# A change to a kernel

A Trainium2 kernel in raw Bass. Each change is traced through the code before it is run; then its result is given, and at the end why.

## The inputs

From the reference program:

~~~python
D_MODEL = 1024
BATCH = 1
SEQ = 256
DEPTH = 2
N_MIXERS = 2
N_RWKV_LAYERS = (DEPTH + 1) // 2
N_ATTN_LAYERS = DEPTH // 2
RMS_EPS = 1e-6
N_MOD = 6
RWKV_HEAD = 64
RWKV_HEADS = D_MODEL // RWKV_HEAD
D_DECAY_LORA = 64
D_AAA_LORA = 64
D_GATE_LORA = 128
RWKV_GN_EPS = 64e-5
N_DIRS = 2
N_SHIFT_MIX = 6
ATTN_GROUPS = ((128, 1), (512, 4), (2048, 16))
N_GROUPS = len(ATTN_GROUPS)
ATTN_HEADS = 8
ATTN_HEAD_DIM = D_MODEL // ATTN_HEADS
QKV_WIDTH = N_GROUPS * 3 * ATTN_HEADS * ATTN_HEAD_DIM
Q_BLOCK = 64
NEG_INF = -1e30
N_EXPERT_GROUPS = 4
EXPERTS_PER_GROUP = 8
TOP_K_INNER = 2
D_EXPERT = D_MODEL // 4
PLE_DIM = 256
HEAD_DIM = 64
DIFF_HEADS = 4
DSA_HEADS = 8
IDX_HEADS = 8
IDX_DIM = 64
TOPK_MAX = 256
N_GROUPS_2 = 4
TOP_K_IN_GROUP = 2
D_EXPERT_2 = 256
ROPE_THETA = 500000.0
ROT_DIM = HEAD_DIM // 4
Q_BLOCK_2 = 128
LN_EPS = 1e-5
NEG_INF_2 = -1e30
ALPHA = (2 * DEPTH) ** 0.25
BETA = (8 * DEPTH) ** -0.25
DIFF_WIDTH = DIFF_HEADS * 2 * HEAD_DIM
def setup_inputs(seed=0):
    out = dict(first_inputs(seed))
    for name, value in second_inputs(seed + 1).items():
        if name != "x":
            out[name + "_2"] = value
    return out
def setup_inputs(seed=0):
    import zlib
    import numpy as np
    out = dict(_drawn_inputs(seed))
    spreads = {}
    factors = {'norm_tm_g': 3.221,
     'rw_ln_w': 4.915,
     'rw_ln_b': 5.738,
     'moe_router_g_b': 4.126,
     'moe_router_e_b': 4.551,
     'diff_subln_g_2': 8.0,
     'ln1_g_2': 3.022,
     'ln1_b_2': 2.935,
     'b_route_group_2': 8.0,
     'b_route_expert_2': 6.328,
     'ln2_g_2': 3.303,
     'ln2_b_2': 3.112}
    for name, (base, spread) in spreads.items():
        noise = np.random.default_rng([zlib.crc32(name.encode()), seed]).standard_normal(out[name].shape)
        drawn = base * np.exp(spread * noise) if base else spread * noise
        out[name] = __import__('jax').numpy.asarray(drawn.astype(out[name].dtype))
    for name, factor in factors.items():
        out[name] = (out[name] * factor).astype(out[name].dtype)
    return out
~~~

## The kernel

This version passes the check below. Parts that the changes do not touch are left out, as marked.

~~~python
import math
from contextlib import ExitStack
import numpy as np
import concourse.bass as bass
from concourse import mybir
F32 = mybir.dt.float32
I32 = mybir.dt.int32
ALU = mybir.AluOpType
ACT = mybir.ActivationFunctionType
X = mybir.AxisListType.X
MUL, ADD, SUB, MAX = ALU.mult, ALU.add, ALU.subtract, ALU.max
P = 128
T, D = 256, 1024
TILES = T // P
K8 = D // P
DEPTH = 2
# ... lines 17 to 24 left out
HALF = 512
# ... lines 26 to 31 left out
EXPERTS = N_GROUPS * PER_GROUP
F = 256
ROUNDS, WIDE = 11, 4
CAP = P // WIDE
EX = (WIDE - 1) * ROUNDS
# ... lines 37 to 40 left out
W_IN_HALVES = [SEG["dq"], SEG["dk"], SEG["dv"], SEG["sq"], SEG["sk"], SEG["sv"]] + [SEG["ga"] + j * HALF for j in range(4)]
# ... lines 42 to 45 left out
ALPHA = (2 * DEPTH) ** 0.25
# ... lines 47 to 49 left out
        self.sem, self.base = sem, 0
# ... lines 51 to 54 left out
class Chain:
    def __init__(self, sem):
        self.sem, self.n = sem, 0
    def mark(self, ins):
        self.n += 1
        ins.then_inc(self.sem, 1)
    def link(self, eng, ins):
        self.mark(ins)
# ... lines 63 to 66 left out
    def take(self, n):
        assert self.at + n <= self.width, (self.at + n, self.width)
        v = self.buf[:, self.at:self.at + n]
        self.at += n
        return v
class Core:
    pass
def plan_streams(a):
# ... lines 75 to 80 left out
    def moe(layer, i, gate, up, down):
# ... lines 82 to 85 left out
        def first(q, ws=range(WIDE - 1)):
            for e, w in ((w * ROUNDS + q, w) for w in ws):
                if e < EXPERTS:
                    for half, v in enumerate((g, u)):
                        units.append(v[e])
                        tags.append((f"{'gu'[half]}{layer}", e))
                        places.append(("first", (WIDE - 1) * q + w, half))
        def second(q, ws=range(WIDE - 1)):
            for e, w in ((w * ROUNDS + q, w) for w in ws):
                if e < EXPERTS:
                    units.append(d[e])
                    tags.append((f"d{layer}", e))
                    places.append(("second", (WIDE - 1) * q + w, 0))
        first(0)
        first(1, (1, 2))
        second(1, (1, 2))
# ... lines 102 to 109 stand in the diff
    def conditions(i, spans):
        return jobs(a["ada_w"][i], [(j * D, D) for j in spans])
    def woven(name, main, i, places, each):
        side = conditions(i, LATER)
        units, tags = [], []
        for m, u in enumerate(main):
            units.append(u)
            tags.append((name, m))
# ... lines 118 to 123 left out
    for i in range(DEPTH):
# ... lines 125 to 139 left out
    for i in range(DEPTH):
        plan.append(("taken", SCRATCH))
        plan.append((f"win{i}", jobs(a["w_in_2"][i], [(SEG["iq"], SEG["ga"] - SEG["iq"])]) +
                     jobs(a["w_in_2"][i], [(c0, HALF) for c0 in W_IN_HALVES], per=4)))
# ... lines 144 to 149 left out
        units = moe(DEPTH + i, i, a["w_exp_gate_2"], a["w_exp_up_2"], a["w_exp_down_2"])
        plan += [(f"moe{DEPTH + i}", *(v[:6] for v in units)), ("hold", 0), (f"moe{DEPTH + i}", *(v[6:] for v in units))]
    return plan
def make_core(nc, ctx, a):
# ... lines 154 to 162 left out
    k.gate_row = sb("gate_rows", [P, 2, D])
# ... lines 164 to 169 left out
    k.ada_cols = sb("condition_columns", [P, DEPTH, 8, K8])
    k.desc = sb("descending", [P, PER_GROUP])
    k.places = sb("places", [P, PLACES])
    k.stat = sb("statistics", [P, 64])
    k.cos = sb("cos", [P, TILES, ROT // 2])
    k.sin = sb("sin", [P, TILES, ROT // 2])
    k.ps = ctx.enter_context(nc.psum_tensor("ps", [P, 8, HALF], F32))
# ... lines 177 to 179 left out
    k.used, k.used_second = sem("units_used"), sem("second_layers_used")
# ... lines 181 to 184 left out
        Signal(sem(n)) for n in ("small_landed", "early_landed", "router_landed", "stored"))
# ... lines 186 to 189 left out
        Signal(sem(n)) for n in ("ada_read", "ada_made", "ada_moved", "ada_rows", "lora_landed", "norm_ready", "ada_landed"))
# ... lines 191 to 193 left out
        Signal(sem(name)) for name in (
            "columns_moved", "rotated", "turned_in", "features_moved", "index_made", "index_moved", "units_scored",
            "units_scaled", "units_exp", "units_mixed", "units_turned", "units_moved", "units_valued", "units_out",
            "branch_ready"))
# ... lines 198 to 202 left out
    (k.slots_built, k.gated_built, k.taken, k.taken_act, k.taken_vec, k.turned, k.hidden_moved, k.gated_moved, k.silu_ready,
     k.hidden_ready, k.out_half, k.out_moved0, k.out_moved1) = (
        Signal(sem(name)) for name in (
            "slots_built", "gated_built", "tokens_taken", "taken_by_scalar", "taken_by_vector", "turned", "hidden_moved",
            "gated_moved", "silu_ready", "hidden_ready", "out_half", "out_moved0", "out_moved1"))
    (k.route_logits, k.route_turned, k.route_ranks, k.route_steps, k.route_exp, k.route_rows, k.route_constants,
     k.embed_turned, k.embed_ready, k.gates_ready) = (
        Signal(sem(name)) for name in (
            "route_logits", "route_turned", "route_ranks", "route_steps", "route_exponents", "route_rows", "route_constants",
            "embed_turned", "embed_ready", "gates_ready"))
    k.over_landed = [sem(f"overflow_landed{i}") for i in range(2 * DEPTH)]
    k.over_turn = [sem(f"overflow_turn{i}") for i in range(2 * DEPTH)]
# ... lines 215 to 222 left out
        Signal(sem(name)) for name in ("squares_ready", "bonus_ready", "variance_ready", "roots_ready",
                                       "output_ready"))
    k.plan, k.starts, k.stops, n = [], {}, [], 0
    k.slots, k.last, k.rounds, ring = [], [-1] * BESIDE.stop, [0] * BESIDE.stop, range(SLOTS)
    k.at, k.freed, k.turn = {}, [], {}
    for name, units, *tags in plan_streams(a):
# ... lines 229 to 242 left out
        def take(at, sem_, count):
            k.slots.append((at, k.last[at], k.rounds[at]))
            k.last[at] = len(k.slots) - 1
            k.rounds[at] += 1
            k.freed.append((sem_, count))
        if len(tags) == 2:
            layer = int(name[3:])
            if layer not in k.turn:
                age = lambda at: k.last[at]
                k.turn[layer] = (sorted(range(0, 8, 2), key=age) + [*BESIDE[0:4:2]],
                                 sorted(range(8, SLOTS), key=age) + [*BESIDE[4:]])
            for kind, m, half in tags[1]:
                if kind == "first":
                    take(k.turn[layer][0][m % 6] + half, k.used, start + 2 * m + half + 1)
                else:
                    take(k.turn[layer][1][m % 6], k.used_second, EXPERTS * layer + m + 1)
# ... lines 259 to 278 left out
def ahead(k, sp, end, most=None):
# ... lines 280 to 283 left out
    if most is not None:
# ... lines 285 to 299 left out
def project_tokens(k, pe, units, xT, rows, width, set_, per=2, ready=None, tile_done=None, tiles=(0, 1), release=None):
    halves = [(0, min(HALF, width))] + ([(HALF, width - HALF)] if width > HALF else [])
    for u in range(rows // per):
        landed(k, pe, units[u])
        if ready is not None:
            ready(u)
        w = unit(k, units[u], width, per)
        def product(kk, tile):
            s = per * u + kk
            for h, (c0, n) in enumerate(halves):
                mm = pe.matmul(k.ps[:, set_ * 4 + tile * 2 + h, 0:n], xT[:, s, tile * P:(tile + 1) * P],
                               w[:, kk, c0:c0 + n], start=(s == 0), stop=(s == rows - 1))
                if release is not None and (kk, tile, h) == (0, 0, 0) and release(u):
                    mm.then_inc(k.used, release(u))
            return mm
        if tile_done is None or u + 1 < rows // per:
# ... lines 316 to 325 left out
def project_features(k, pe, units, xT, rows, set_, ready=None, release=None):
    for u in range(rows // 2):
        landed(k, pe, units[u])
        if ready is not None:
            ready(u)
        w = unit(k, units[u], D)
        for kk in range(2):
            s = 2 * u + kk
            for m in range(K8):
# ... lines 335 to 337 left out
                if release is not None and (kk, m) == (0, 0) and release(u):
# ... lines 339 to 353 left out
        mm = pe.matmul(k.ps[:, bank_, m * K8 + s:m * K8 + s + 1], acc[:, s:D:K8], ones, start=True, stop=True)
    mm.then_inc(k.ada_made.sem, 1)
def condition_rows(k, pe, acc, bank_):
    ones = k.desc[:, PER_GROUP - 1:PER_GROUP].to_broadcast([P, P])
    for h in range(2):
        mm = pe.matmul(k.ps[:, bank_ + h, :], ones, acc[:, h * HALF:(h + 1) * HALF], start=True, stop=True)
    mm.then_inc(k.ada_made.sem, 1)
def condition_halves(k, pe, acc, bank_):
    ones = k.desc[:, PER_GROUP - 1:PER_GROUP].to_broadcast([P, 32])
    for h in range(2):
        mm = pe.matmul(k.ps[32 * h:32 * h + 32, bank_, :], ones, acc[:, h * HALF:(h + 1) * HALF], start=True, stop=True,
# ... lines 365 to 369 left out
def condition_out(k, link, vec, i, norm, bank_, m, spans):
    for n, j in enumerate(spans):
        src = k.mod[:, j, :] if bank_ is None else k.ps[:, bank_, (m + n) * K8:(m + n + 1) * K8]
# ... lines 373 to 376 left out
def load_gate_bias(k, eng, i, rows, landed_):
    for g in range(2):
        for h in range(2):
            c0, r = (3 * g + 2) * D + h * HALF, 32 * (2 * g + h)
            eng.dma_start(rows[r:r + 1, :], k.a["ada_b"][i:i + 1, c0:c0 + HALF]).then_inc(landed_.sem, 16)
def add_gate_bias(vec, link, acc, rows, g):
    for h in range(2):
        r, c = 32 * (2 * g + h), slice(h * HALF, (h + 1) * HALF)
# ... lines 385 to 408 left out
def opening_phase(k, b):
# ... lines 410 to 428 left out
    for i in range(DEPTH):
# ... lines 430 to 434 left out
    with k.nc.Block() as block:
# ... lines 436 to 442 left out
        def _(pool):
            link = lambda ins: k.pool_chain.link(pool, ins)
# ... lines 445 to 461 left out
        def _(pe):
# ... lines 463 to 469 left out
            for m in range(4, 8):
                landed(k, pe, n0 + m)
                w = unit(k, n0 + m, D)
                for kk in range(2):
                    s = 2 * (m - 4) + kk
                    for h in range(2):
                        r = 32 * (2 * kk + h)
                        mm = pe.matmul(k.ps[r:r + 32, 5, :], k.cond[:, s:s + 1].to_broadcast([P, 32]),
                                       w[:, kk, h * HALF:(h + 1) * HALF], start=(m == 4), stop=(m == 7),
# ... lines 479 to 483 left out
            for s in range(K8):
                for h in range(2):
                    mm = pe.matmul(k.ps[h * CH:(h + 1) * CH, 4, K8 + s:K8 + s + 1], accs[1][:, s:HALF:K8], pick[:, h:h + 1],
# ... lines 487 to 489 left out
        def _(vec):
            link = lambda ins: k.vec_chain.link(vec, ins)
# ... lines 492 to 527 left out
            link(vec.tensor_copy(accs[1][:, 0:HALF], k.ps[:, 5, :]))
# ... lines 529 to 544 left out
        def _(act):
            link = lambda ins: k.act_chain.link(act, ins)
# ... lines 547 to 589 left out
def to_features_phase(k, src, dst, rows, end, norm=None, loaded=0, first=None):
# ... lines 591 to 594 left out
    with k.nc.Block() as block:
# ... lines 596 to 599 left out
        def _(act):
            if norm is not None:
# ... lines 602 to 604 left out
            for s in range(shared, rows):
                t = k.ps[:, s // 2, (s % 2) * T:(s % 2 + 1) * T]
                if norm is None:
                    k.act_chain.mark(act.activation(dst[:, s, :], t, ACT.Copy))
# ... lines 609 to 613 left out
        def _(pe):
            if first is not None:
                condition_columns(k, pe, first[1], 4, 1)
            if norm is not None:
                keep_awake(k, pe, 6, 8 if first is not None else 19)
# ... lines 619 to 621 left out
            transposes(k, pe, src if norm is None else xn, rows, 0).then_inc(k.pe_done.sem, 1)
            if norm is not None:
                keep_awake(k, pe, 6, 7)
        @block.vector
        def _(vec):
            link = lambda ins: k.vec_chain.link(vec, ins)
            if norm is not None:
# ... lines 629 to 634 left out
                if first is not None:
# ... lines 636 to 643 left out
            for s in range(shared):
                t = k.ps[:, s // 2, (s % 2) * T:(s % 2 + 1) * T]
                if norm is None:
# ... lines 647 to 653 left out
    if first is not None:
        k.ada_made.close(2)
    if norm is not None:
        k.vec_done.close(2)
        k.act_done.close(1)
def residual_phase(k, name, xT, which, first=()):
    n0 = k.starts[name]
    with k.nc.Block() as block:
        @block.sync
        def _(sp):
            ahead(k, sp, n0 + 4 + 4 * len(first))
        @block.tensor
        def _(pe):
            project_tokens(k, pe, range(n0, n0 + 4), xT, K8, D, 0, tile_done=k.tile_done)
            if first:
                pe.wait_ge(k.used, n0 + 4)
            for m in range(4 * len(first)):
                pe.wait_ge(k.ada_read.sem, k.ada_read.at(m + 1))
                pe.sem_inc(k.used, 1)
                if m == 3:
                    condition_columns(k, pe, first[0], 4, 0)
                    keep_awake(k, pe, 6, 10)
            if not first:
                keep_awake(k, pe, 6, 11)
        @block.vector
        def _(vec):
            link = lambda ins: k.vec_chain.link(vec, ins)
            def conditions(units):
                for m in units if first else ():
# ... lines 683 to 695 left out
def v3(ap, a, n):
    return ap.rearrange("p (a n) -> p a n", a=a)
STAGES = tuple(2 ** s for s in range(1, int(math.log2(CH)) + 1))
FS = 256
# ... lines 700 to 752 left out
def rwkv_project_phase(k, b):
# ... lines 754 to 759 left out
    with k.nc.Block() as block:
# ... lines 761 to 768 left out
        def _(act):
# ... lines 770 to 772 left out
            for j, dst in enumerate((b.rT, b.kT, b.v)):
# ... lines 774 to 777 left out
                act.activation(dst, bank(k, 4 * (j % 2), 4).rearrange("p (t d) -> p t d", t=dst.shape[1]),
                               ACT.Copy).then_inc(k.act_done.sem, 1)
            act.wait_ge(k.ada_made.sem, k.ada_made.at(4))
            act.activation(k.gate_row[:, :, :], v3(bank(k, 4, 4), 2, D), ACT.Copy).then_inc(k.ada_moved.sem, 1)
# ... lines 782 to 784 left out
            act.activation(b.ta, k.ps[:, 1, 0:T], ACT.Copy).then_inc(k.act_done.sem, 1)
# ... lines 786 to 913 left out
def rwkv_jobs():
    place, made, moved, settled, turn = {}, [0, 0], [0, 0], {}, 0
# ... lines 916 to 934 left out
def rwkv_mix_phase(k, b):
# ... lines 936 to 956 left out
    extra = c.take(2 * TILES * FS)
# ... lines 958 to 998 left out
    with k.nc.Block() as block:
# ... lines 1000 to 1241 left out
        def _(act):
# ... lines 1243 to 1248 left out
            def move_bonus(n):
                job_made(act, "bonus", 0, n)
                act.activation(bonus[:, n % 3], job_bank("bonus", 0, n)[:, 0:16], ACT.Copy).then_inc(move_done("bonus", 0, n), 1)
# ... lines 1252 to 1258 left out
            def move_tokens(kind, z, n):
                job_made(act, kind, z, n)
                dst = {"at": aw[:, z, :, 0], "bt": lq[:, z, :, 2], "kt": ktok[:, z]}[kind]
                act.activation(dst.rearrange("p (q o) n -> p q o n", q=2),
                               job_bank(kind, z, n).rearrange("p (o q n) -> p q o n", q=2, n=CH),
                               ACT.Copy).then_inc(move_done(kind, z, n), 1)
            def move_inverse(z, n, i):
                products(act, z, n, at_inv(i))
                act.activation(inv[:, z].rearrange("p o n -> p (o n)"), k.ps[:, 4 * z + 1, :],
                               ACT.Copy).then_inc(k.inverse_ready[z].sem, 1)
# ... lines 1269 to 1271 left out
            def move_inverse_t(n, i):
                products(act, 1, n, at_invt(i))
                act.activation(invT[:, 1].rearrange("p o n -> p (o n)"), k.ps[:, 4, :],
                               ACT.Copy).then_inc(k.inverse_t_ready[1].sem, 1)
# ... lines 1276 to 1280 left out
            for n in range(NB):
# ... lines 1282 to 1318 left out
                for z in range(2):
                    products(act, z, n, MV)
                    act.activation(aw[:, z, :, 1], v3(k.ps[:, 4 * z + 2, :], 8, CH), ACT.Copy).then_inc(k.values_ready[z].sem, 1)
                for z in range(2):
                    products(act, z, n, W)
                    act.activation(wg[:, z, 4:8].rearrange("p o w n -> p (o w n)"), k.ps[:, 4 * z + 1, :],
                                   ACT.Copy).then_inc(k.solved_ready[z].sem, 1)
                for z in range(2):
# ... lines 1327 to 1330 left out
                    for par in range(2):
                        act.activation(y[:, z, par], k.ps[:, 4 * z + par, 0:256].rearrange("p (m t n) -> p m t n", m=2, t=TILES),
                                       ACT.Copy).then_inc(k.output_copied[z].sem, 1)
            finish_roots(NB - 1)
        @block.vector
        def _(vec):
            link = lambda ins: k.vec_chain.link(vec, ins)
# ... lines 1338 to 1386 left out
            def finish_squares(n):
                link(vec.tensor_tensor(extra, ysb, ysb, MUL))
            def finish_variances(n):
                link(vec.tensor_reduce(var, per_head(extra), X, ADD))
# ... lines 1391 to 1402 left out
            def finish_extra(n):
                job_moved(vec, "bonus", 0, n)
                for z in range(2):
                    mark(vec.tensor_tensor(extra.rearrange("p (z t h n) -> p z t h n", z=2, t=TILES, n=HN)[:, z],
# ... lines 1407 to 1410 left out
            def finish_sum(n):
                link(vec.tensor_tensor(ysb, ysb, extra, ADD))
            def finish_gates(n):
                for z in range(2):
                    job_made(vec, "gate", z, n)
                    vec.tensor_tensor(ysb[:, z * HALF:(z + 1) * HALF], ysb[:, z * HALF:(z + 1) * HALF], job_bank("gate", z, n),
# ... lines 1417 to 1545 left out
def router_loads(k, i):
# ... lines 1547 to 1550 left out
    if i < DEPTH:
# ... lines 1552 to 1557 left out
    else:
        j = i - DEPTH
# ... lines 1560 to 1564 left out
def load_router(k, eng, i):
    if i < 2 * DEPTH:
        for dst, src in router_loads(k, i):
            eng.dma_start(dst, src).then_inc(k.router_landed.sem, 16)
def route_parts(k, i, logits_at, ranks_at):
    a = k.a
    first = i < DEPTH
    NR = N_GROUPS + EXPERTS
    c = Carver(k.region, k.region_w)
    k.key, k.gate = (c.take(ROUNDS * TILES * WIDE).rearrange("p (q t w) -> p q t w", q=ROUNDS, t=TILES) for _ in range(2))
    k.over = v3(c.take(TILES * EXPERTS), EXPERTS, TILES)
    k.count = c.take(1).bitcast(I32)
    k.spare = v3(c.take(2 * ROUNDS), 2, ROUNDS).bitcast(I32)
    k.xm = c.take(TILES * D).rearrange("p (t s m) -> p t s m", t=TILES, s=K8)
    k.moe_end = c.at
    before, ones, weigh = (c.take(P) for _ in range(3))
# ... lines 1581 to 1584 left out
    largest, spare = c.take(ROUNDS), v3(c.take(2 * ROUNDS), 2, ROUNDS)
# ... lines 1586 to 1591 left out
    m0, mm, pg, m1, m2, ex, w1, w2 = (cols[:, j, :] for j in range(8))
# ... lines 1593 to 1614 left out
    def ranks(pe):
        pe.wait_ge(k.route_steps.sem, k.route_steps.at(3))
        pe.wait_ge(k.route_constants.sem, k.route_constants.at(1))
        if first:
# ... lines 1619 to 1624 left out
    def start_sums(pe):
        pe.wait_ge(k.route_steps.sem, k.route_steps.at(4))
        for b in range(4):
            pe.matmul(k.ps[:, b, :], k.ident[:, :] if first else weigh, k.x[:, b // 2, (b % 2) * HALF:(b % 2 + 1) * HALF],
                      start=True, stop=True)
    def copy_rows(act):
        for tile in range(TILES):
            k.act_chain.mark(act.activation(k.xm[:, tile], k.x[:, tile].rearrange("p (m s) -> p s m", s=K8), ACT.Copy))
        act.wait_ge(k.act_chain.sem, k.act_chain.n)
    def move_rows(act):
        act.wait_ge(k.route_turned.sem, k.route_turned.at(1))
        act.activation(k.xm.rearrange("p t s m -> p (t s m)"), bank(k, 4, 4), ACT.Copy).then_inc(k.route_rows.sem, 1)
# ... lines 1637 to 1641 left out
    def constants(pool):
        link = lambda ins: k.pool_chain.link(pool, ins)
        link(pool.memset(ones, 1.0))
        if not first:
# ... lines 1646 to 1653 left out
        link(pool.iota(order_.bitcast(I32), pattern=[[1, WIDE - 1], [0, ROUNDS]], base=0, channel_multiplier=0))
        for z in range(2):
            for w in range(WIDE - 1):
                for odd in range(2):
                    link(pool.memset(slots_of[:, z, w * ROUNDS + odd:(w + 1) * ROUNDS:2], float(k.turn[i][z][3 * odd + w])))
        pool.sem_inc(k.route_constants.sem, 1)
    def choose(vec):
        link = lambda ins: k.vec_chain.link(vec, ins)
# ... lines 1662 to 1681 left out
        link(vec.scalar_tensor_tensor(out=e2, in0=oh1, scalar=-BIG, in1=sel, op0=MUL, op1=ADD))
# ... lines 1683 to 1711 left out
        link(vec.scalar_tensor_tensor(out=above, in0=totals, scalar=float(WIDE), in1=order_, op0=MUL, op1=ADD))
        link(vec.tensor_reduce(largest, by_round(above), X, MAX))
        link(vec.tensor_tensor(by_round(pick), by_round(above),
                               largest.rearrange("p (q a) -> p q a", a=1).to_broadcast([P, ROUNDS, WIDE - 1]), ALU.is_equal))
# ... lines 1716 to 1722 left out
        link(vec.scalar_tensor_tensor(out=other, in0=other, scalar=float(CAP), in1=each(pick), op0=SUB, op1=MUL))
        link(vec.tensor_reduce(k.key[:, :, :, 0], by_round(other), X, ADD))
        link(vec.tensor_scalar(limit, pick, float(CAP), float(CAP), MUL, ADD))
# ... lines 1726 to 1731 left out
    def close():
# ... lines 1733 to 1735 left out
        if first:
# ... lines 1737 to 1822 left out
def experts_phase(k, i, extra=None):
    a = k.a
    j = i % DEPTH
    wg, wu, wd = ((a["moe_w_gate"], a["moe_w_up"], a["moe_w_down"]) if i < DEPTH else
                  (a["w_exp_gate_2"], a["w_exp_up_2"], a["w_exp_down_2"]))
    wg = wg[j].rearrange("g e (p k) f -> (g e) p (k f)", k=K8)
    wu = wu[j].rearrange("g e (p k) f -> (g e) p (k f)", k=K8)
    wd = wd[j].rearrange("g e (p r) n -> (g e) p (r n)", r=2)
# ... lines 1831 to 1839 stand in the diff
    c.at = KEPT
    over_w = v3(c.take(3 * SLOT), 3, SLOT)
    over_silu, over_hid, over_hidT = (v3(c.take(TILES * F), TILES, F) for _ in range(3))
    landed_, turn_ = k.over_landed[i], k.over_turn[i]
    OVER_STEPS = 7
    def experts_of(q):
        return [e for e in range(q, EXPERTS, ROUNDS)]
    def slot(kind, e, width=1):
# ... lines 1848 to 1854 left out
    seconds_used = lambda q: EXPERTS * i + min((WIDE - 1) * (q + 1), EXPERTS)
    def wait_pair(eng, sig, q):
        eng.wait_ge(sig.sem, sig.at(q + 1))
    def first_layer_done(eng, q):
        eng.wait_ge(k.used, firsts_used(q))
    def column(v, q):
        return v[:, q].rearrange("p t (w n) -> p t w n", n=1).to_broadcast([P, TILES, WIDE, CAP])
# ... lines 1862 to 1866 left out
    with k.nc.Block() as block:
# ... lines 1868 to 1878 left out
        def _(pe):
            def general(e):
# ... lines 1881 to 1894 left out
                mm.then_inc(turn_, 1)
                pe.wait_ge(turn_, OVER_STEPS * e + 7)
                w = v3(over_w[:, 2], 2, D)
                for r in range(2):
                    for tile in range(TILES):
                        for h in range(2):
                            mm = pe.matmul(k.ps[:, 2 * tile + h, :], over_hidT[:, r, tile * P:(tile + 1) * P],
                                           w[:, r, h * HALF:(h + 1) * HALF], start=False, stop=True, skip_group_check=True)
# ... lines 1903 to 1908 stand in the diff
                                       slots[:, tile].rearrange("p w n -> p (w n)"), start=(tile == 0), stop=(tile == 1))
                    if s % 4 == 3:
                        mm.then_inc(k.taken.sem, 1)
            def taken_out(q):
                wait_pair(pe, k.taken_act, q)
                wait_pair(pe, k.taken_vec, q)
            def turn(q, hidden, slots_):
                if hidden:
                    wait_pair(pe, k.hidden_ready, q)
                    for r in range(2):
                        mm = pe.transpose(k.ps[:, 7, r * P:(r + 1) * P], hid[:, r:F:2], k.ident[:, :])
                if slots_:
                    wait_pair(pe, k.gated_built, q + 1)
                    if q >= 0:
                        wait_pair(pe, k.gated_moved, q)
                    for tile in range(TILES):
                        mm = pe.transpose(k.ps[:, 7, T + tile * P:T + (tile + 1) * P],
                                          gated[:, tile].rearrange("p w n -> p (w n)"), k.ident[:, :])
                mm.then_inc(k.turned.sem, 1)
            numbered = k.store[:, 0:BESIDE.stop * SLOT].rearrange("p (m x) -> p m x", x=SLOT)
            spare = {}
            def first_layer(q):
                spare[q] = [pe.value_load(k.spare[0:1, z, q:q + 1], min_val=0, max_val=BESIDE.stop - 2 + z) for z in range(2)]
                taken_out(q)
                if q:
                    wait_pair(pe, k.hidden_ready, q - 1)
                wait_slots(pe, "gu", q)
                es = experts_of(q)
                for s in range(K8):
                    for w in range(WIDE):
                        both = (numbered[:, bass.ds(spare[q][0], 2)] if w == 0 else
                                v3(slot("g", es[min(w, len(es)) - 1], 2), 2, SLOT))
                        mm = pe.matmul(v3(k.ps[w * CAP:(w + 1) * CAP, 6, :], 2, F), xe[:, q % 2, s, w],
                                       both[:, :, s * F:(s + 1) * F], start=(s == 0), stop=(s == K8 - 1), skip_group_check=True)
                mm.then_inc(k.used, 2 * len(es))
            def second_layer(q):
                wait_pair(pe, k.hidden_moved, q)
# ... lines 1946 to 1952 stand in the diff
                    for r in range(2):
# ... lines 1954 to 1960 stand in the diff
                        mm.then_inc(k.out_half.sem, 1)
                mm.then_inc(k.used_second, len(es))
            def scatter(q):
# ... lines 1964 to 1984 stand in the diff
        def _(act):
            def general(e):
                act.wait_ge(turn_, OVER_STEPS * e + 2)
                act.activation(over_silu, v3(k.ps[:, 4, :], TILES, F), ACT.Silu).then_inc(turn_, 1)
# ... lines 1989 to 2003 stand in the diff
            def general(e):
                vec.wait_ge(turn_, OVER_STEPS * e + 3)
                vec.tensor_tensor(over_hid, v3(k.ps[:, 5, :], TILES, F), over_silu, MUL).then_inc(turn_, 1)
                vec.wait_ge(turn_, OVER_STEPS * e + 4)
                gate = k.over[:, bass.ds(e, 1)].rearrange("p a (t n) -> p (a t) n", n=1)
                if i < DEPTH:
                    down = v3(over_w[:, 2], 2, D)
                    vec.tensor_tensor(down, down, k.gate_row[:, 1:2, :].to_broadcast([P, 2, D]), MUL)
                vec.tensor_tensor(over_hid, over_hid, gate.to_broadcast([P, TILES, F]), MUL).then_inc(turn_, 1)
                vec.wait_ge(turn_, OVER_STEPS * e + 6)
                vec.tensor_copy(over_hidT, v3(k.ps[:, 6, :], 2, T)).then_inc(turn_, 1)
                vec.wait_ge(turn_, OVER_STEPS * e + 8)
            def build(q):
                ids = k.places[:, 0:CAP].rearrange("p (a b n) -> p a b n", a=1, b=1).to_broadcast([P, TILES, WIDE, CAP])
                if q:
                    wait_pair(vec, k.turned, q - 1)
                vec.tensor_tensor(slots, ids, column(k.key, q), ALU.is_equal).then_inc(k.slots_built.sem, 1)
                wait_pair(vec, k.slots_built, q)
                vec.tensor_tensor(gated, slots, column(k.gate, q), MUL).then_inc(k.gated_built.sem, 1)
            def move_gated(q):
                wait_pair(vec, k.turned, q)
                vec.tensor_copy(gatedT[:, q % 2], k.ps[:, 7, T:2 * T]).then_inc(k.gated_moved.sem, 1)
# ... lines 2026 to 2031 stand in the diff
            build(1)
            for q in range(ROUNDS):
                wait_pair(vec, k.silu_ready, q)
# ... lines 2035 to 2055 stand in the diff
    for sig in (k.slots_built, k.gated_built, k.hidden_moved, k.gated_moved,
                k.silu_ready, k.hidden_ready, k.out_half, k.out_moved0, k.out_moved1):
        sig.close(ROUNDS)
    k.taken.close(2 * ROUNDS)
    k.taken_act.close(ROUNDS)
    k.taken_vec.close(ROUNDS)
    k.turned.close(ROUNDS + 1)
def moe_sums_phase(k):
    with k.nc.Block() as block:
# ... lines 2065 to 2068 left out
        def _(act):
            k.act_chain.link(act, act.activation(k.x[:, 1], bank(k, 2, 2), ACT.Copy))
def qkv_phase(k, b):
    qkv, ada = ([k.at[name, m] for m in range(n)] for name, n in (("qkv", 36), ("ada1", 16)))
    accs = (k.gate_row[:, 0], k.gate_row[:, 1]) * 2
# ... lines 2074 to 2078 left out
    gate_bias = c.take(HALF)
# ... lines 2080 to 2083 left out
    halves = m.take(HALF)
    apart = b.away[:, len(GROUPS) - 1]
    with k.nc.Block() as block:
# ... lines 2087 to 2093 left out
        def _(vec):
            link = lambda ins: k.vec_chain.link(vec, ins)
# ... lines 2096 to 2116 left out
            for step, m in enumerate(COLUMNS + ROWS):
# ... lines 2118 to 2125 left out
                else:
                    link(vec.tensor_copy(k.gate_row[:, step - 2], bank(k, 0 if step == 2 else 4, 2)))
# ... lines 2128 to 2158 left out
        def _(act):
            load_gate_bias(k, act, 1, gate_bias, k.lora_landed)
            for n, (g, j) in enumerate(jobs):
# ... lines 2162 to 2164 left out
                act.activation(dst, v3(src, dst.shape[1], dst.shape[2]), ACT.Copy,
# ... lines 2166 to 2174 left out
def dilated_phase(k, b):
# ... lines 2176 to 2186 left out
    with k.nc.Block() as block:
        @block.tensor
        def _(pe):
# ... lines 2190 to 2195 left out
            def turned(h):
# ... lines 2197 to 2219 left out
            for h in range(AH):
                turned(h)
# ... lines 2222 to 2226 left out
        def _(act):
# ... lines 2228 to 2234 left out
            for h in range(AH):
                if h:
                    act.wait_ge(k.values_made.sem, k.values_made.at(h))
                for tile in range(TILES):
                    act.wait_ge(k.probs_turned[tile].sem, k.probs_turned[tile].at(h + 1))
                    k.act_chain.mark(act.activation(pT[:, 0:2, tile], v3(bank(k, 5 + tile), 2, T), ACT.Copy))
                k.act_chain.link(act, act.activation(pT[:, 2], v3(bank(k, 7), TILES, T), ACT.Copy))
# ... lines 2242 to 2245 left out
        def _(vec):
            link = lambda ins: k.vec_chain.link(vec, ins)
# ... lines 2248 to 2274 left out
def norm_columns(k, i):
    a = k.a
    return {DEPTH - 1: (a["final_g"],), DEPTH: (a["ln2_g_2"][0], a["ln2_b_2"][0])}.get(i, ())
# ... lines 2278 to 2290 left out
def move_normed_act(k, act, n, bank0):
    act.wait_ge(k.columns_landed.sem, k.columns_landed.at(16 * n))
    act.wait_ge(k.pe_done.sem, k.pe_done.at(1))
    for s in range(K8 // 2, K8):
        t = k.ps[:, bank0 + s // 2, (s % 2) * T:(s % 2 + 1) * T]
        if n == 2:
            ins = act.activation(k.xT[:, s, :], t, ACT.Identity, scale=k.scale_col[:, 0, s:s + 1], bias=k.scale_col[:, 1, s:s + 1])
        else:
            ins = act.activation(k.xT[:, s, :], t, ACT.Copy, scale=k.scale_col[:, 0, s:s + 1])
        k.act_chain.mark(ins)
    act.wait_ge(k.act_chain.sem, k.act_chain.n)
def move_normed_vec(k, vec, n, bank0):
    vec.wait_ge(k.columns_landed.sem, k.columns_landed.at(16 * n))
    vec.wait_ge(k.pe_done.sem, k.pe_done.at(1))
    for s in range(K8 // 2):
        t = k.ps[:, bank0 + s // 2, (s % 2) * T:(s % 2 + 1) * T]
        if n == 2:
            ins = vec.tensor_scalar(k.xT[:, s, :], t, k.scale_col[:, 0, s:s + 1], k.scale_col[:, 1, s:s + 1], MUL, ADD)
        else:
            ins = vec.tensor_scalar(k.xT[:, s, :], t, k.scale_col[:, 0, s:s + 1], None, MUL)
        k.vec_chain.mark(ins)
    vec.wait_ge(k.vec_chain.sem, k.vec_chain.n)
def rms_rows_phase(k, gain):
# ... lines 2314 to 2316 left out
    with k.nc.Block() as block:
# ... lines 2318 to 2324 left out
        def _(act):
            act.dma_start(k.gate_row[:, 0], gain.partition_broadcast(P)).then_inc(k.rows_landed.sem, 16)
# ... lines 2327 to 2329 left out
            act.activation(k.x[:, 1], k.x[:, 1], ACT.Copy, scale=ss[:, 1:2]).then_inc(k.act_done.sem, 2)
            move_normed_act(k, act, 1, 4)
        @block.vector
        def _(vec):
            link = lambda ins: k.vec_chain.link(vec, ins)
# ... lines 2335 to 2348 left out
def layer_norm_phase(k, gain, bias, n_used, product=None, embed=None, at=0, features=False):
# ... lines 2350 to 2352 left out
    if features:
        row, off = k.gate_row[:, 0], k.gate_row[:, 1]
    plain = product is not None or features
    mean, var, minus = k.stat[:, 0:TILES], k.stat[:, TILES:2 * TILES], k.stat[:, 2 * TILES:2 * TILES + 1]
    def sums(tile):
        return bank(k, 2 * tile, 2) if product is None else k.x[:, tile]
    with k.nc.Block() as block:
        @block.sync
        def _(sp):
            ahead(k, sp, n_used if embed is None else embed.end)
        @block.tensor
        def _(pe):
            if product is not None:
# ... lines 2366 to 2369 left out
        def _(act):
            link = lambda ins: k.act_chain.link(act, ins)
            act.dma_start(row, gain.partition_broadcast(P)).then_inc(k.rows_landed.sem, 16)
            act.dma_start(off, bias.partition_broadcast(P)).then_inc(k.rows_landed.sem, 16)
            if product is not None:
                load_columns(k, act, (gain, bias))
            if embed is not None:
                embed.load(act)
            if product is None:
# ... lines 2379 to 2381 left out
            link(act.activation(sq1, sums(1), ACT.Copy, accum_out=minus))
            link(act.activation(minus, minus, ACT.Copy, scale=-1.0 / D))
# ... lines 2384 to 2387 left out
            if plain:
                act.wait_ge(k.vec_done.sem, k.vec_done.at(3))
                act.activation(k.x[:, 1], k.x[:, 1], ACT.Copy, scale=var[:, 1:2]).then_inc(k.act_done.sem, 1)
# ... lines 2391 to 2393 left out
        def _(vec):
            link = lambda ins: k.vec_chain.link(vec, ins)
            mark = k.vec_chain.mark
            for tile in reversed(range(TILES)):
                if tile == 0 or product is None:
# ... lines 2399 to 2401 left out
                if product is not None and tile == 1:
# ... lines 2403 to 2405 left out
            if product is not None:
# ... lines 2407 to 2433 left out
    if product is not None:
# ... lines 2435 to 2453 left out
def second_front_phase(k, b, i):
# ... lines 2455 to 2479 left out
    def score(tile, w=None):
        c0 = T if tile == 0 else 0
        return k.ps[:, 4:6, c0:c0 + keys(tile)] if w is None else k.ps[:, 4 + w, c0:c0 + keys(tile)]
    def weights(tile):
        return v3(k.ps[:, 7 - tile, 0:2 * keys(tile)], 2, keys(tile))
    with k.nc.Block() as block:
# ... lines 2486 to 2497 left out
        def _(pe):
            def quarter(q):
                j, c = q // 4, q % 4
                per, width = (2, SEG["ga"] - SEG["iq"]) if j == 0 else (4, HALF)
# ... lines 2502 to 2506 left out
                for kk in range(2):
                    s_ = 2 * c + kk
                    row = w[:, s_ % per]
                    for tile in range(TILES):
                        x = k.xT[:, s_, tile * P:(tile + 1) * P]
                        mm = pe.matmul(k.ps[:, 2 * (j % 2) + tile, :], x, row[:, 0:HALF], start=(s_ == 0), stop=(s_ == K8 - 1))
                        if j == 0:
                            mm = pe.matmul(k.ps[:, 4, tile * P:tile * P + width - HALF], x, row[:, HALF:width],
# ... lines 2515 to 2526 left out
            def index_scores(tile):
# ... lines 2528 to 2530 left out
                for hd in range(SH):
# ... lines 2532 to 2534 left out
                    mm = pe.matmul(k.ps[:, 4 + (1 + tile) * par + at // HALF, at % HALF:at % HALF + keys(tile)],
# ... lines 2536 to 2609 left out
        def _(act):
# ... lines 2611 to 2613 left out
            def columns_out(j):
                used_up(k, act, n0 + 4 + 2 * j)
                src = k.ps[:, 2 * (j % 2):2 * (j % 2) + 2, :]
                if j == 0:
                    k.act_chain.mark(act.activation(b.h[:, :, SEG["iq"]:SEG["iq"] + HALF], src, ACT.Copy))
                    n = SEG["ga"] - SEG["iq"] - HALF
                    k.act_chain.link(act, act.activation(b.h[:, :, SEG["iq"] + HALF:SEG["ga"]],
                                                         v3(k.ps[:, 4, 0:TILES * P], TILES, P)[:, :, 0:n], ACT.Copy))
# ... lines 2622 to 2624 left out
                if c0 < SEG["ga"]:
                    ins = act.activation(b.h[:, :, c0:c0 + HALF], src, ACT.Copy)
                else:
                    g, c0 = divmod(c0 - SEG["ga"], D)
                    ins = act.activation(b.sg[:, g, :, c0:c0 + HALF], src, ACT.Sigmoid)
                ins.then_inc(k.columns_moved.sem, 1)
            def features_out(count, bank0, slot0, slots):
                for g in range(0, slots, 2):
                    n = min(2, slots - g)
                    act.wait_ge(k.turned_in.sem, k.turned_in.at(count + g // 2 + 1))
                    act.activation(b.f[:, slot0 + g:slot0 + g + n], v3(k.ps[:, bank0 + g // 2, 0:n * T], n, T),
                                   ACT.Copy).then_inc(k.features_moved.sem, 1)
# ... lines 2637 to 2682 left out
        def _(vec):
# ... lines 2684 to 2736 left out
            def unit_out(u):
                vec.wait_ge(k.units_valued.sem, k.units_valued.at(u + 1))
                src = v3(k.ps[:, 7, T:2 * T], TILES, P)
                if u < DH:
                    ins = vec.tensor_copy(b.ya[:, :, u * P:(u + 1) * P], src)
                else:
                    dst = b.yb[:, :, (u - DH) * P:(u - DH + 1) * P]
                    ins = vec.tensor_tensor(dst.rearrange("p t (w n) -> p t w n", w=2),
# ... lines 2745 to 2747 left out
                ins.then_inc(k.units_out.sem, 1)
# ... lines 2749 to 2836 left out
def second_layer_phases(k, i):
# ... lines 2838 to 2871 left out
    def load(act):
        act.dma_start(p_tok, a["p_2"][i, 0].rearrange("(t p) d -> p t d", p=P)).then_inc(k.early_landed.sem, 16)
        act.wait_ge(k.embed_turned.sem, k.embed_turned.at(1))
        act.activation(pT, v3(k.ps[:, 4, :], 2, T), ACT.Copy).then_inc(k.embed_ready.sem, 1)
# ... lines 2876 to 2954 left out
~~~

## The check

Each version is built for the chip and then run in the instruction-level simulator with its race detector on. The run must end, and the outputs must be finite and agree with the reference within bounds. A version can fail by a data race, a semaphore race, a deadlock, NaN or inf, wrong values, a read of memory that it has not written, or a refusal by the build. The simulator fills memory that was never written with NaN and refuses most reads of bytes that still belong to an earlier tile.

## Change 1, to the kernel above

~~~diff
--- before.py
+++ after.py
@@ -102,8 +102,10 @@
         first(1, (0,))
         second(0)
         second(1, (0,))
+        first(2)
         for q in range(2, ROUNDS):
-            first(q)
+            if q + 1 < ROUNDS:
+                first(q + 1)
             second(q)
         assert len(units) == 3 * EXPERTS
         return units, tags, places
@@ -1831,9 +1833,9 @@
     n0 = k.starts[f"moe{i}"]
     c = Carver(k.region, k.region_w, k.moe_end)
     slots, gated = (c.take(TILES * P).rearrange("p (t w n) -> p t w n", t=TILES, w=WIDE) for _ in range(2))
-    gatedT = v3(c.take(2 * T), 2, T)
+    gatedT = v3(c.take(3 * T), 3, T)
     silu_out, hid = c.take(F), c.take(F)
-    hidT = v3(c.take(2 * P), 2, P)
+    hidT = c.take(2 * 2 * P).rearrange("p (b r n) -> p b r n", b=2, r=2)
     out = c.take(D)
     xe = c.take(2 * K8 * P).rearrange("p (b s w n) -> p b s w n", b=2, s=K8, w=WIDE)
     assert c.at <= KEPT
@@ -1903,6 +1905,9 @@
                 mm.then_inc(turn_, 1)
             def take_tokens(q):
                 wait_pair(pe, k.slots_built, q)
+                if q > 2:
+                    wait_pair(pe, k.out_moved0, q - 3)
+                    wait_pair(pe, k.out_moved1, q - 3)
                 for s in range(K8):
                     for tile in range(TILES):
                         mm = pe.matmul(k.ps[:, 4 + s // 4, (s % 4) * P:(s % 4 + 1) * P], k.xm[:, tile, s],
@@ -1946,7 +1951,7 @@
                 if q:
                     wait_pair(pe, k.out_moved0, q - 1)
                     wait_pair(pe, k.out_moved1, q - 1)
-                taken_out(min(q + 1, ROUNDS - 1))
+                taken_out(min(q + 2, ROUNDS - 1))
                 wait_slots(pe, "d", q)
                 es = experts_of(q)
                 for h in range(2):
@@ -1954,7 +1959,7 @@
                         for w in range(WIDE):
                             both = (numbered[:, bass.ds(spare[q][1], 1)].rearrange("p a (z x) -> p (a z) x", z=2) if w == 0 else
                                     v3(slot("d", es[min(w, len(es)) - 1]), 2, D))
-                            mm = pe.matmul(k.ps[w * CAP:(w + 1) * CAP, 4 + h, :], hidT[:, r, w * CAP:(w + 1) * CAP],
+                            mm = pe.matmul(k.ps[w * CAP:(w + 1) * CAP, 4 + h, :], hidT[:, q % 2, r, w * CAP:(w + 1) * CAP],
                                            both[:, r, h * HALF:(h + 1) * HALF], start=(r == 0), stop=(r == 1),
                                            skip_group_check=True)
                     if h == 0:
@@ -1964,21 +1969,28 @@
                 for h, moved in enumerate((k.out_moved0, k.out_moved1)):
                     wait_pair(pe, moved, q)
                     for tile in range(TILES):
-                        pe.matmul(k.ps[:, 2 * tile + h, :], gatedT[:, q % 2, tile * P:(tile + 1) * P],
+                        pe.matmul(k.ps[:, 2 * tile + h, :], gatedT[:, q % 3, tile * P:(tile + 1) * P],
                                   out[:, h * HALF:(h + 1) * HALF], start=False, stop=True, skip_group_check=True)
             take_tokens(0)
             turn(-1, False, True)
-            for q in range(ROUNDS):
+            for q in range(ROUNDS - 1):
                 first_layer(q)
-                if q + 1 < ROUNDS:
-                    take_tokens(q + 1)
-                turn(q, True, q + 1 < ROUNDS)
-                second_layer(q)
-                scatter(q)
-                if q == 1 and extra is not None:
+                take_tokens(q + 1)
+                turn(q, True, True)
+                if q:
+                    second_layer(q - 1)
+                    scatter(q - 1)
+                if q == 2 and extra is not None:
                     for b in range(4):
                         pe.matmul(k.ps[:, b, :], k.ident[:, :], extra[:, b // 2, (b % 2) * HALF:(b % 2 + 1) * HALF],
                                   start=False, stop=True, skip_group_check=True)
+            q = ROUNDS - 1
+            first_layer(q)
+            second_layer(q - 1)
+            turn(q, True, False)
+            scatter(q - 1)
+            second_layer(q)
+            scatter(q)
             overflow(pe, general)
             pe.transpose(k.ps[:, 7, 0:P], k.ident[:, :], k.ident[:, :]).then_inc(k.used, EXPERTS)
         @block.scalar
@@ -1989,15 +2001,19 @@
             def take_tokens(q):
                 act.wait_ge(k.taken.sem, k.taken.at(2 * q + 1))
                 act.activation(xe[:, q % 2, 0:4].rearrange("p s w n -> p (s w n)"), k.ps[:, 4, :], ACT.Copy).then_inc(k.taken_act.sem, 1)
+            def move_out(q):
+                if i >= DEPTH:
+                    wait_pair(act, k.out_half, q)
+                    act.activation(out[:, 0:HALF], k.ps[:, 4, :], ACT.Copy).then_inc(k.out_moved0.sem, 1)
             take_tokens(0)
             for q in range(ROUNDS):
                 first_layer_done(act, q)
                 act.activation(silu_out, k.ps[:, 6, 0:F], ACT.Silu).then_inc(k.silu_ready.sem, 1)
                 if q + 1 < ROUNDS:
                     take_tokens(q + 1)
-                if i >= DEPTH:
-                    wait_pair(act, k.out_half, q)
-                    act.activation(out[:, 0:HALF], k.ps[:, 4, :], ACT.Copy).then_inc(k.out_moved0.sem, 1)
+                if q:
+                    move_out(q - 1)
+            move_out(ROUNDS - 1)
             overflow(act, general)
         @block.vector
         def _(vec):
@@ -2026,6 +2042,19 @@
             def take_tokens(q):
                 vec.wait_ge(k.taken.sem, k.taken.at(2 * q + 2))
                 vec.tensor_copy(xe[:, q % 2, 4:8].rearrange("p s w n -> p (s w n)"), k.ps[:, 5, :]).then_inc(k.taken_vec.sem, 1)
+            def move_hidden(q):
+                wait_pair(vec, k.turned, q + 1)
+                vec.tensor_copy(hidT[:, q % 2].rearrange("p r n -> p (r n)"), k.ps[:, 7, 0:T]).then_inc(k.hidden_moved.sem, 1)
+            def move_out(q):
+                if i < DEPTH:
+                    wait_pair(vec, k.out_half, q)
+                    vec.tensor_tensor(out[:, 0:HALF], k.ps[:, 4, :], k.gate_row[:, 1, 0:HALF], MUL).then_inc(k.out_moved0.sem, 1)
+                vec.wait_ge(k.used_second, seconds_used(q))
+                if i < DEPTH:
+                    ins = vec.tensor_tensor(out[:, HALF:D], k.ps[:, 5, :], k.gate_row[:, 1, HALF:D], MUL)
+                else:
+                    ins = vec.tensor_copy(out[:, HALF:D], k.ps[:, 5, :])
+                ins.then_inc(k.out_moved1.sem, 1)
             build(0)
             take_tokens(0)
             move_gated(0)
@@ -2035,21 +2064,14 @@
                 vec.tensor_tensor(hid, k.ps[:, 6, F:2 * F], silu_out, MUL).then_inc(k.hidden_ready.sem, 1)
                 if q + 1 < ROUNDS:
                     take_tokens(q + 1)
-                wait_pair(vec, k.turned, q + 1)
-                vec.tensor_copy(hidT.rearrange("p r n -> p (r n)"), k.ps[:, 7, 0:T]).then_inc(k.hidden_moved.sem, 1)
-                if q + 1 < ROUNDS:
+                    move_hidden(q)
                     move_gated(q + 1)
                 if q + 2 < ROUNDS:
                     build(q + 2)
-                if i < DEPTH:
-                    wait_pair(vec, k.out_half, q)
-                    vec.tensor_tensor(out[:, 0:HALF], k.ps[:, 4, :], k.gate_row[:, 1, 0:HALF], MUL).then_inc(k.out_moved0.sem, 1)
-                vec.wait_ge(k.used_second, seconds_used(q))
-                if i < DEPTH:
-                    ins = vec.tensor_tensor(out[:, HALF:D], k.ps[:, 5, :], k.gate_row[:, 1, HALF:D], MUL)
-                else:
-                    ins = vec.tensor_copy(out[:, HALF:D], k.ps[:, 5, :])
-                ins.then_inc(k.out_moved1.sem, 1)
+                if q:
+                    move_out(q - 1)
+            move_hidden(ROUNDS - 1)
+            move_out(ROUNDS - 1)
             vec.sem_inc(turn_, 1)
             overflow(vec, general)
             used_up(k, vec, n0 + 3 * EXPERTS)
~~~

### Trace

1. Hunks in order.
 - Plan: `first(2)` is emitted before the loop, then `first(q+1)` precedes `second(q)`.
 - Carver: `gatedT` goes from 2 to 3 buffers (+256 words) and `hidT` from 1 to 2 (+256 words).
 - PE `take_tokens` (banks 4, 5): new waits on `out_moved0/1` of q-3.
 - `second_layer`: `taken_out(min(q+2, 10))`, reading `hidT[:, q % 2, r, ...]`.
 - `scatter`: `gatedT[:, q % 3]`.
 - PE loop: `second_layer`/`scatter` lag one round, with a tail for q=10; `extra` moves to q==2.
 - Act: `move_out(q-1)` follows the take, and a last `move_out` follows the loop.
 - Vec: `move_hidden` and `move_out` become helpers; `move_out` lags, and the tail has `move_hidden(10)`, `move_out(10)`.

2. Plan contents. ROUNDS=11, WIDE-1=3, and `spare` and `over` fit EXPERTS=32. Emitted firsts are 0, 1(w1,2), 1(w0), 2, then 3..10 from q=2..9. Seconds are 1(w1,2), 0, 1(w0), 2..10. Each occurs once, so the assert holds. Round 10 has experts 10 and 21 (32 is excluded), giving m=30, 31. `v[:6]` is still `first(0)`, 3 experts by 2 units.

3. Can the load order deadlock against the PE order? Pair slots are `m % 6`, so the load of first(q+1) waits for `used` from PE first(q-1); the load of second(q) waits for `used_second` from second(q-2). PE order is first(q-1), second(q-3)..., first(q), second(q-1). Middle trip q=5: the load of first(6) needs PE first(4), whose loads come earlier; the load of second(5) needs PE second(3), run after first(4), again loaded earlier. Load second(9) needs second(7), and second(10) needs second(8), which PE runs in trip 9 after first(9). No cycle. Counts `start + 2*m + half + 1` and `EXPERTS*layer+m+1` still rise in m order on PE.

4. PE order by hand: take0, turn-1; F0, take1, turn0; F1, take2, turn1, S0, scat0; F2, take3, turn2, S1, scat1, extra; ... F9, take10, turn9, S8, scat8; F10, S9, turn10, scat9, S10, scat10.

5. Banks 4/5. take1 follows F0 with `taken_out(0)`; take2 follows F1 with `taken_out(1)`. S0 overwrites after `taken_out(2)`, so take2's copies are out. take3 waits for out_moved(0), and scat0 has also waited for it. S9 asks for taken_out(10), as F10 did. S10 waits for out_moved(9). No writer meets a pending reader.

6. turn(q) formerly came after S(q-1), which waited on hidden_moved(q-1); in the trips that wait now falls after turn(q). Can turn(q) overwrite `ps[:, 7, 0:T]` while `move_hidden(q-1)` reads? turn(q) first does `wait_pair(pe, k.hidden_ready, q)`. That increment belongs to the hid product of trip q, queued on Vector behind move_hidden(q-1) of trip q-1. The Trainium skill's VectorE page says a next op does not start until the pipe empties, except that one that is not held starts earlier, while warning that this is no visibility fence for a same-engine read-after-write. Here the earlier op is a PSUM read, and the ScalarE/VectorE queues are strict FIFO. The later product also reads PSUM and writes hid, so its completion follows the earlier read's streaming. In trip q a wait on silu_ready(q) sits between too.

7. Does turn10 lose more? It has `slots_` False, so only hidden_ready(10). move_hidden(9) and move_gated(10) both precede that product on Vector. The gatedT data itself is read only at scat10, after out_moved(10) and, before that, S10's hidden_moved(10), which is issued later on Vector.

8. gatedT. move_gated(q+1) writes slot (q+1)%3, last read by scatter(q-2). It waits for turned count q+2, raised by turn(q), which PE issues after scat(q-2) in trip q-1. q=2: slot 0, scat0 ran in trip 1. q=9: slot 1, held by round 7, scat7 in trip 8. With two slots this would have hit scatter(q-1), which is later than turn(q); three is exactly enough. Matmuls complete in order, so the turn increment covers the scatter.

9. hidT. move_hidden(q) writes slot q%2, last read by S(q-2), before turn(q). q=10: S8 precedes turn10. PE S(q) waits for hidden_moved(q). Shape: `hidT[:, q % 2]` is [P, 2, P], flattened to 256 columns against T=256; stationary slice [P, 32] is legal.

10. hid, silu_out and bank 6. hid(q) is written after move_hidden(q-1) saw turn(q-1) finish. F(q) waits for hidden_ready(q-1) before bank 6, and the silu of q follows F(q). Unchanged in effect.

11. slots/gated: build(q+2) waits for turned count q+2, after take(q+1) and turn(q). take(q+1) needs slots_built(q+1), built a trip before. xe: the copy of q+1 follows PE take(q+1), itself after F(q-1). Fine.

12. out: move_out(q) waits for out_half(q), issued after scat(q-1) in the trips. In the tail, S9 follows scat8 and S10 follows scat9. The upper half waits for `seconds_used(q)`, raised by S(q), same order.

13. Deadlock on waits. Trip q, Vector: silu(q), hid(q), take(q+1), turned q+2, build, out_half(q-1). PE: take(q+1) needs out_moved(q-2), done in trip q-1 by Vector and Act. turn(q) needs hid(q), gated_built(q+1), gated_moved(q), all earlier. S(q-1) needs taken_out(q+1), which Act issues before move_out(q-1). Trip 10: Vector does hid(10), move_out(9), move_hidden(10), move_out(10); PE does S9, turn10, scat9, S10. Each Vector wait is fed by a PE item whose needs are earlier. Closed.

14. Counts at close: taken 22, taken_act/vec 11, turned 12, hidden_moved 11, out_moved 11, gated_moved 1+10=11. All match.

15. `spare[q][1]` is now used after spare[q+1] is loaded, so three register values live together; how registers are assigned is not printed. Slot contents stay valid, since they are freed only by S(q)'s `used_second`.

16. `extra` is added after scat1 as before, on banks 0-3 with start=False. Its bytes come from unprinted lines; no printed new write precedes it except the grown buffers.

17. Space: moe_end = 176+64+1+22+2048 = 2311 words; new buffers 512+768+512+512+1024+2048 = 5376; end 7687 words, formerly 7175. `assert c.at <= KEPT` decides, and KEPT is left out.

18. Forecast: every rotated buffer and bank is closed. The riskiest access is turn(q) onto bank 7 without hidden_moved(q-1), closed by `wait_pair(pe, k.hidden_ready, q)` behind the Vector queue. Remaining risks are KEPT and register lifetime. A pass is expected.

Verdict before the run: it passes the check (chance of passing: 84 in 100).

### Result

The version produced NaN or inf.

~~~text
NonfiniteError: statistics has 11 nonfinite elements, 4.296875%
~~~

## Trying a fix

The message counts 11 nonfinite elements in `statistics`; 11 is 4.296875% of 256, likely one value per token over both tiles. Change 1 gives `gatedT` three buffers and makes `scatter` read `gatedT[:, q % 3, ...]`, but the printed `move_gated` still writes `gatedT[:, q % 2]`. Rounds 0 and 1 agree. Round 2 is written to buffer 0 and read from buffer 2, which no instruction of the experts phase fills, so leftover or unwritten bytes weigh `out`. Round 3 is written to 1 and read from 0. The changed index in `scatter` set it off. The repair must make writer and reader agree; returning `scatter` to `q % 2` would let `move_gated(q + 1)` overwrite what `scatter(q - 1)` has yet to read. The `hidT` and `xe` indices already agree.

~~~diff
--- before.py
+++ after.py
@@ -2039,5 +2039,5 @@
             def move_gated(q):
                 wait_pair(vec, k.turned, q)
-                vec.tensor_copy(gatedT[:, q % 2], k.ps[:, 7, T:2 * T]).then_inc(k.gated_moved.sem, 1)
+                vec.tensor_copy(gatedT[:, q % 3], k.ps[:, 7, T:2 * T]).then_inc(k.gated_moved.sem, 1)
             def take_tokens(q):
                 vec.wait_ge(k.taken.sem, k.taken.at(2 * q + 2))
~~~

Every round now writes and reads the same buffer. `move_gated(q + 1)` reuses the buffer of round q-2, and its wait for `turn(q)` follows `scatter(q - 2)` on the PE queue. No count or space total moves. What may still show is a fault hidden by the NaN: `turn(q)` onto bank 7 without a direct `hidden_moved` wait, or an unprinted user of the bytes under the grown buffers. Both look less likely than a pass. Chance of passing: 88 in 100.

The patched version passed the check.

The run confirms the patch; the patched version was not run on a chip. It cures the fault, adds no wait, and keeps the third buffer and the one-round lag. "Rounds 0 and 1 agree" holds for the indices only: for `i < DEPTH`, `move_gated(2)` had refilled buffer 0 before `scatter(0)`, and `move_gated(3)` buffer 1 before `scatter(1)`. The reading of 256 as one value per token was a guess at left-out lines.

## Why change 1 failed

The rule comes from the code: the writer and the reader of a rotating buffer must use the same index, and a slot may be written again only after its last read. Before the change both sides used `q % 2`, and PE issued `scatter(q)` before `turn(q + 1)`, for which `move_gated(q + 2)` waits. A chip would be harmed: the matmul would take whatever bytes lie in slot 2, and other rounds' gates.

The trace in hindsight. Step 8 is false. It states "move_gated(q+1) writes slot (q+1)%3", but the kernel prints `vec.tensor_copy(gatedT[:, q % 2], k.ps[:, 7, T:2 * T])`, and no hunk of change 1 touches that line. The modulus was taken from the carved size and the reader without quoting the writer. Step 1 listed the `scatter` index and the wider `gatedT`, yet no step asked whether the unchanged writer followed. Step 8 even noted that two slots would collide with a later scatter, which is what the real writer does. Step 18, "every rotated buffer and bank is closed", fell with it. Step 3 also slips where it puts second(q-3) between first(q-1) and first(q): PE runs second(q-2) there, as step 4 lists, and the finding of no cycle still holds. Step 13's wait order and step 17's sum of 7687 words recount correctly, but neither tests a slot index. With the writer at `q % 3`, the reuse order that step 8 traced holds in the patched version.

To carry over. When a rotating buffer gains a slot, quote every unchanged line that indexes it, writers first, and tabulate written against read slots up to the first round in which the old and new moduli differ.
